# A change to a kernel

A Trainium2 kernel in Tile for eight cores. Each change is traced through the code before it is run; then its result is given, and at the end why.

## The inputs

From the reference program:

~~~python
D_MODEL = 1024
BATCH = 1
SEQ = 256
DEPTH = 2
CTX_LEN = 256
GRID_W = 64
ATTN_WIDTH = D_MODEL // 2
RWKV_WIDTH = D_MODEL - ATTN_WIDTH
ATTN_QK_DIM = 64
ATTN_V_DIM = 2 * ATTN_QK_DIM
ATTN_HEADS = ATTN_WIDTH // ATTN_V_DIM
ROPE_THETA = 10000.0
Q_BLOCK = 128
SUBLN_EPS = 1e-5
RWKV_HEAD = 64
RWKV_HEADS = RWKV_WIDTH // RWKV_HEAD
DECAY_LORA = 32
AAA_LORA = 32
MV_LORA = 32
GATE_LORA = 96
LNX_EPS = 64e-5
IN_SIZES = (ATTN_WIDTH, ATTN_WIDTH, ATTN_WIDTH,
            RWKV_WIDTH, RWKV_WIDTH, RWKV_WIDTH,
            2 * DECAY_LORA, 2 * AAA_LORA, GATE_LORA)
N_IN = sum(IN_SIZES)
D_FF = 2816
N_EXPERTS = 8
TOP_K = 2
D_FF_EXPERT = 3584
NORM_EPS = 1e-6
kernel_name = "hybrid_diffattn_rwkv7_moe_dit"
~~~

The reference program's inputs, by name, type and shape, before any split over the cores:

~~~text
x: bfloat16 [1, 256, 1024]
c: bfloat16 [1, 1024]
ctx: bfloat16 [1, 256, 1024]
c_ctx: bfloat16 [1024]
ada_w: bfloat16 [2, 1024, 6144]
ada_b: bfloat16 [2, 6144]
norm1_g: bfloat16 [2, 1024]
norm2_g: bfloat16 [2, 1024]
w_in: bfloat16 [2, 1024, 3296]
w_out: bfloat16 [2, 1024, 1024]
diff_lambda: bfloat16 [2, 4, 64]
subln_g: bfloat16 [2, 128]
rwkv_mu: bfloat16 [2, 3, 2, 512]
rwkv_w0: bfloat16 [2, 2, 512]
rwkv_w2: bfloat16 [2, 2, 32, 512]
rwkv_a0: bfloat16 [2, 2, 512]
rwkv_a2: bfloat16 [2, 2, 32, 512]
rwkv_v0: bfloat16 [1, 512]
rwkv_v1: bfloat16 [1, 512, 32]
rwkv_v2: bfloat16 [1, 32, 512]
rwkv_g2: bfloat16 [2, 96, 512]
rwkv_k_k: bfloat16 [2, 512]
rwkv_k_a: bfloat16 [2, 512]
rwkv_r_k: bfloat16 [2, 512]
lnx_w: bfloat16 [2, 512]
lnx_b: bfloat16 [2, 512]
ffn_w1: bfloat16 [1, 1024, 2816]
ffn_w3: bfloat16 [1, 1024, 2816]
ffn_w2: bfloat16 [1, 2816, 1024]
router_w: bfloat16 [1, 1024, 8]
exp_w1: bfloat16 [1, 8, 1024, 3584]
exp_w3: bfloat16 [1, 8, 1024, 3584]
exp_w2: bfloat16 [1, 8, 3584, 1024]
final_g: bfloat16 [1024]
~~~

## The kernel

This version passes the check below. Parts that the changes do not touch are left out, as marked.

~~~python
import contextlib
import math
import ml_dtypes
import numpy as np
import concourse.bass as bass
from concourse import mybir
BF = mybir.dt.bfloat16
HF = mybir.dt.float16
F32 = mybir.dt.float32
F32R = mybir.dt.float32r
I32 = mybir.dt.int32
A = mybir.AluOpType
F = mybir.ActivationFunctionType
# ... lines 14 to 39 left out
def _tables():
    p = np.arange(128)
    P, Q = np.meshgrid(p, p, indexing="ij")
    chunk = (P // 64) == (Q // 64)
# ... lines 44 to 57 left out
    iota = np.broadcast_to(np.arange(256), (128, 256))
# ... lines 59 to 79 left out
class Kernel:
# ... lines 81 to 84 left out
        self.tanhs, self.lnset, self.lnlast = [], None, None
    def T(self, pool, shape, dt, tag, bufs=None):
        self.n += 1
        key = (getattr(pool, "name", id(pool)), tag)
        kw = {} if bufs is None else {"bufs": bufs}
        return pool.tile(list(shape), dt, name=f"{tag}_{self.n}", tag=tag, **kw)
    def PS(self, tag, shape=(128, 512), dt=F32, bufs=None):
        bufs = {"n0": 3, "n1": 3}.get(tag, bufs)
        return self.T(self.psum, shape, dt, tag, bufs)
# ... lines 94 to 99 left out
    def gather(self, out, in_):
        self.exchange(out, in_, repeat="R p f -> S p R f")
    def a2a(self, out, in_):
        self.exchange(out, in_, rearrange="R P S F -> S P R F")
# ... lines 104 to 107 left out
    def logexp(self):
        i = self.nc.scalar.preload_act_table_set("natural_log_exp_and_others")
        self.nosync(i, *self.tanhs)
        self.tanhs = []
        self.lnset = i
    def tanh(self, out, in_, **kw):
        i = self.nc.scalar.activation(out=out, in_=in_, func=F.Tanh, **kw)
        self.tanhs.append(i)
        if self.lnlast is not None:
            self.nosync(i, self.lnlast)
        return i
    def rsqrt(self, out, in_, scale, eps):
        bias = 0.0 if eps is None else self.eps[eps][: out.shape[0], :]
        i = self.nc.scalar.activation(out=out, in_=in_, func=F.Ln, scale=scale, bias=bias)
        self.nosync(i, self.lnset)
        self.lnlast = self.nc.scalar.activation(out=out, in_=out, func=F.Exp, scale=-0.5)
    def run(self):
# ... lines 125 to 151 stand in the diff
    def load(self, out, in_, after=None):
        i = self.nc.sync.dma_start(out=out, in_=in_)
        if after is not None:
            self.after(i, after)
        return i
    def after(self, later, earlier, sync=True):
        cls = mybir.DependencyClass.Sync if sync else mybir.DependencyClass.NoSync
        info = mybir.DependencyInfo(cls, mybir.DependencyReason.DATA)
        self.tc.add_manual_dep(later.ins, earlier.ins.name, info, reason="paced load")
    def setup(self):
        nc, ins, per, wp = self.nc, self.ins, self.per, self.wp
        T = self.T
# ... lines 164 to 171 left out
        self.idb = idt[:]
# ... lines 173 to 199 left out
        onesb = T(per, [128, 128], BF, "onesb")
        onesr = T(per, [128, 128], F32R, "onesr")
        idf = T(per, [128, 128], F32, "idf")
        idh = T(per, [128, 128], HF, "idh")
# ... lines 204 to 219 left out
        self.onesr, self.onesb, self.idf, self.idh, self.id2, self.smask = onesr, onesb, idf[:], idh, id2[:], smask
        pc = T(per, [128, 166], F32, "pc")
        pa = self.PS("n0", (128, 32), BF)
# ... lines 223 to 225 left out
        self.g1, self.g2, self.gf = pc[:, 16:32], pc[:, 32:48], pc[:, 48:56]
        sc = T(per, [128, 8, 4], BF, "sc")
        cc = T(per, [128, 2, 8], F32, "cc")
        th = T(per, [128, 2, 8], F32, "cth")
# ... lines 230 to 243 left out
        pa = self.PS("n1", (128, 96), BF)
# ... lines 245 to 256 left out
        cb = T(per, [128, bft.shape[1]], BF, "cb")
        self.load(cb[:], bfd[:], put)
        self.load_head_small(0)
        first = self.embed(xall)
# ... lines 261 to 265 left out
        self.rotm, self.trim, self.iota = cb[:, 1280:1408], cb[:, 1408:1536], cb[:, 1536:1792]
# ... lines 267 to 283 left out
        self.rwt = T(per, [128, 8, 9], BF, "rwt")
        self.load(self.rwt[:, :, 0:8], ins["router_w"][0].rearrange("(k p) n -> p k n", p=128), first)
        self.load(self.rwt[:, :, 8:9], ins["router_w"][0].rearrange("(k p) n -> p k n", p=128)[:, :, bass.ds(pid, 1)], first)
        self.win, self.wo, self.ffn = [w0], [wo0], (f1, f3, f2)
        pa = self.PS("n0", (128, 38), BF)
        nc.tensor.transpose(pa[:], raB[:], self.idb[0:38, 0:38])
        pb = self.PS("n1", (64, 64), BF)
# ... lines 291 to 293 left out
        nc.scalar.copy(out=ph[0:64, :], in_=pb[:, 0:19])
        nc.scalar.copy(out=ph[64:128, :], in_=pb[:, 0:19])
# ... lines 296 to 313 left out
    def setup2(self):
        nc, ins, per, wp, T = self.nc, self.ins, self.per, self.wp, self.T
# ... lines 316 to 324 left out
        self.after(red, self.hlast, sync=False)
# ... lines 326 to 344 left out
        tp = self.PS("pj", (128, 512), BF)
        for q in range(4):
            nc.tensor.transpose(tp[:, q * 128 : q * 128 + 128], wvr[:, q * 128 : q * 128 + 128], self.idb)
        nc.scalar.copy(out=wvt[:].rearrange("p q n -> p (q n)"), in_=tp[:])
# ... lines 349 to 351 left out
        nc.scalar.copy(out=pay2[:, 20:68].bitcast(HF), in_=ep[:, 0:96])
# ... lines 353 to 367 left out
        em = T(self.per, [128, 8, 96], HF, "em")
# ... lines 369 to 373 left out
    def load_layer1(self):
        w, rest = self.load_win(self.wl1, 1)
        rest()
        self.win.append(w)
        wo1 = self.T(self.wl1, [128, 8, 1024], BF, "wo1")
        self.load(wo1[:], self.ins["w_out"][1].rearrange("(k p) n -> p k n", p=128))
# ... lines 380 to 391 stand in the diff
        a = self.T(self.per, [128, 8, 2], F32, f"coef{l}{which}")
        nc.vector.tensor_scalar(out=a[:], in0=M[:, l, 3 * which + 1], scalar1=1.0, scalar2=None, op0=A.add)
        i = nc.vector.tensor_tensor(out=a[:], in0=a[:], in1=g[:, 8 * l : 8 * l + 8].unsqueeze(2).to_broadcast([128, 8, 2]), op=A.mult)
        self.AB[l, which] = (a, M[:, l, 3 * which])
        return i
    def modmm(self, sc, ada, t0, nt, dst):
        nc = self.nc
        ps = self.PS("pj")
# ... lines 400 to 402 left out
        st = self.T(self.per, [128, 12, 4], F32, "mst", 2)
        nc.vector.tensor_copy(out=st[:, 0:nt, :].rearrange("p t c -> p (t c)"), in_=ps[:, 0 : 4 * nt])
        return nc.vector.tensor_tensor(out=dst.rearrange("p (t s) -> p t s", s=2), in0=st[:, 0:nt, 0:2], in1=st[:, 0:nt, 2:4], op=A.add)
    def load_win(self, pool, l, a1=None, a2=None):
        W = self.ins["w_in"][l].rearrange("(k p) n -> p k n", p=128)
# ... lines 408 to 411 left out
        for dst, g in ((256, 4), (384, 5), (128, 3), (0, 0), (64, 1)):
# ... lines 413 to 418 left out
    def load_head_small(self, l):
        nc, ins, per, T = self.nc, self.ins, self.per, self.T
# ... lines 421 to 445 left out
    def embed(self, xall):
        nc, wp, T = self.nc, self.wp, self.T
# ... lines 448 to 458 left out
        for i in range(4):
# ... lines 460 to 463 left out
            tp = self.PS(f"n{i % 2}", (128, 8, 128), HF)
# ... lines 465 to 472 left out
        first = None
        for k in range(8):
            for s in range(2):
# ... lines 476 to 479 left out
                else:
                    x = nc.vector.tensor_scalar(out=o, in0=i, scalar1=a_, scalar2=b_, op0=A.mult, op1=A.add)
                    first = first or x
                    self.hlast = x
        self.h = lambda k, s: hT[:, k, s, :]
        self.hall = lambda k: hT[:, k].rearrange("p s t -> p (s t)")
        return first
    def own_tokens(self):
        nc, T, pid = self.nc, self.T, self.pid
        xown = T(self.adap, [64, 1024], BF, "xown")
        self.load(xown[0:32, :], self.ins["ctx"][0][bass.ds(pid * 32, 32), :], self.hlast)
        self.load(xown[32:64, :], self.ins["x"][0][bass.ds(pid * 32, 32), :], self.hlast)
        X = T(self.per, [128, 8, 64], F32, "X")
        tp = self.PS("pj", (128, 8, 64), BF)
        for k in range(8):
            nc.tensor.transpose(tp[:, k, :], xown[:, k * 128 : k * 128 + 128], self.idb[0:64, 0:64])
        nc.scalar.copy(out=X[:], in_=tp[:])
        self.X = X
    def proj(self, l, c0, m, lo=0, halves=False, tag="pj"):
        nc = self.nc
        ps = self.PS(tag)
        w = self.win[l]
        wt = (lambda k: w[:, k, c0 : c0 + m]) if c0 >= 0 else (lambda k: self.em[:, k, :])
        if halves:
            for s in range(2):
                for k in range(8):
                    nc.tensor.matmul(ps[64 * s : 64 * s + m, 0:256], lhsT=wt(k), rhs=self.h(k, s), start=k == 0, stop=k == 7)
        else:
            for k in range(8):
# ... lines 509 to 515 stand in the diff
            nc.scalar.copy(out=st["qT"][:, 0:256], in_=ps[0:64, 0:256])
        nc.scalar.copy(out=st["kT"][:, 0:256], in_=ps[64:128, 0:256])
        qk = T(wk, [128, 256], HF, "qk")
        nc.scalar.copy(out=qk[:], in_=ps[:, 256:512])
        rp = self.PS("pj")
# ... lines 521 to 527 left out
        yield
        vp = self.proj(l, 672, 128)
        vT = T(wk, [128, 512], HF, "vT")
        nc.scalar.copy(out=vT[:], in_=vp[:])
        yield
        tp = self.PS("pj", (128, 512), HF)
        for i in range(4):
            nc.tensor.transpose(tp[:, i * 128 : i * 128 + 128], vT[:, i * 128 : i * 128 + 128], self.idh)
# ... lines 536 to 542 stand in the diff
        for i in range(2):
            qi = 2 * s + i
            sp = self.PS("pj")
            nc.tensor.matmul(sp[:, 0 : nk * 128], lhsT=st["qT"][:, qi * 128 : qi * 128 + 128], rhs=st["kT"][:, 0 : nk * 128], start=True, stop=True)
            mx = T(wk, [128, 1], F32, "amx", 2)
            v.tensor_reduce(out=mx[:], in_=sp[:, 0 : nk * 128], axis=AX.X, op=A.max)
            v.tensor_scalar(out=mx[:], in0=mx[:], scalar1=-0.125, scalar2=None, op0=A.mult)
            pr = T(wk, [128, 512], HF, "apr", 2)
            sm = T(wk, [128, 1], F32, "asm", 2)
            nc.scalar.activation(out=pr[:, 0 : nk * 128], in_=sp[:, 0 : nk * 128], func=F.Exp, scale=0.125, bias=mx[:], accum_out=sm[:])
            v.reciprocal(out=sm[:], in_=sm[:])
            dg = T(wk, [128, 128], HF, "adg", 2)
            v.tensor_scalar(out=dg[:], in0=self.idf, scalar1=sm[:], scalar2=None, op0=A.mult)
            yield
            tp = self.PS("pj")
            for j in range(nk):
                nc.tensor.matmul(tp[:, j * 128 : j * 128 + 128], lhsT=pr[:, j * 128 : j * 128 + 128], rhs=dg[:], start=True, stop=True)
            pt = T(wk, [128, 512], HF, "apt", 2)
# ... lines 561 to 566 left out
            yield
    def mix(self, ps, rows, l, j, dst, lo=0, hi=512):
        nc, ph, der = self.nc, self.ph, self.der
        c = 6 * l + 2 * j
        nc.scalar.activation(out=dst[:, lo:hi], in_=ps[:rows, lo:hi], func=F.Copy, scale=der[:rows, 3 * l + j : 3 * l + j + 1])
        d3 = dst[:, lo:hi].rearrange("p (s t) -> p s t", t=256)
        p3 = ps[:rows, lo:hi].rearrange("p (s t) -> p s t", t=256)
        nc.vector.scalar_tensor_tensor(out=d3[:, :, 1:256], in0=p3[:, :, 0:255], scalar=ph[:rows, c : c + 1], in1=d3[:, :, 1:256], op0=A.mult, op1=A.add)
        nc.vector.scalar_tensor_tensor(out=d3[:, :, 0:255], in0=p3[:, :, 1:256], scalar=ph[:rows, c + 1 : c + 2], in1=d3[:, :, 0:255], op0=A.mult, op1=A.add)
    def rwkv_prep(self, l, R):
        nc, wk, T = self.nc, self.wk, self.T
        v, ph, der = nc.vector, self.ph, self.der
        g = nc.gpsimd
# ... lines 580 to 586 stand in the diff
        v.tensor_copy(out=lo[64:128, :], in_=psl[64:128, :])
        psk = self.proj(l, 256, 128)
        lp = [self.PS("n0"), self.PS("n1")]
        for j in range(2):
            nc.tensor.matmul(lp[j][:], lhsT=self.lora[l][:, 128 * j : 128 * j + 128], rhs=lo[:], start=True, stop=True)
        sg, tha = W("sg"), W("tha")
        self.tanh(sg[:], lp[0][:], scale=0.5, bias=der[:, 6 + l : 7 + l])
        k = W("k")
        self.mix(psk, 128, l, 1, k)
        self.tanh(tha[:], lp[1][:], scale=0.5, bias=der[:, 8 + l : 9 + l])
        psg = self.proj(l, 576, 96, lo_)
        gs = W("gs", HF, 96)
        self.tanh(gs[:, lo_:], psg[0:96, lo_:], scale=0.5)
# ... lines 600 to 638 left out
        kd, kk = W("kd"), sB
        fa = W("fa")
# ... lines 641 to 643 left out
        bT, kT = W("bT", F32R), W("kT_", F32R)
        bh, kh, ah = W("bh", HF), W("kh", HF), W("ah", HF)
# ... lines 646 to 651 left out
        nc.scalar.copy(out=q4(ah[:]), in_=AR[:, :, 0, :])
# ... lines 653 to 666 left out
        nc.scalar.copy(out=vb[:], in_=vv[:])
# ... lines 668 to 672 left out
        rr = W("rr", HF)
        g.tensor_tensor(out=rr[:, lo_:], in0=r[:, lo_:], in1=kd[:, lo_:], op=A.mult)
        VC = T(wk, [128, 2, 2, 2, 64], HF, "Vt")
        tp = self.PS("n0")
        for i in range(2):
            nc.tensor.matmul(tp[:, i * 256 : i * 256 + 256], lhsT=vb[:, i * 128 : i * 128 + 128], rhs=self.cen, start=True, stop=True)
        nc.scalar.copy(out=VC[:].rearrange("p i c s k -> p (i c s k)"), in_=tp[:])
        V = VC[:, :, 1]
        R["V0"] = VC[:, :, 0]
        R.update(AR=AR, bT=bT, kT=kT, ah=ah, bh=bh, kh=kh, V=V, dPC=dPC, rr=rr, gs=gs)
        R["QT"] = T(wk, [128, 4, 128], HF, "QT")
        R["H"] = T(wk, [128, 8, 64], F32, "Hst")
        R["S"] = T(wk, [128, 9, 64], HF, "Sst")
# ... lines 686 to 692 stand in the diff
        tok = lambda i: slice(256 * s + 128 * i, 256 * s + 128 * i + 128)
        tag = f"n{s}"
        NB = lambda: self.PS(tag)
        na = 2 if need_y else 1
        hs = [slice(0, 64), slice(64, 128)]
        def inter(lhs, rhs, n):
            out = []
            for d in range(2):
                b = NB()
                for i in range(2):
                    mm(b[:, 256 * i : 256 * i + n], lhsT=lhs(hs[d], i), rhs=rhs(hs[d], i), start=True, stop=True)
                out.append(b[:].rearrange("p (i a t) -> p i a t", i=2, a=2))
# ... lines 705 to 729 left out
        tp = self.PS(tag, (128, 2, 384), HF)
# ... lines 731 to 735 left out
        nc.scalar.copy(out=Rt[:, :, :, 0, :].rearrange("p d i k -> p i d k"), in_=tp[:, :, 0:128].rearrange("p i (d k) -> p i d k", d=2))
        nc.scalar.copy(out=BK[:].rearrange("p i b k -> p i (b k)"), in_=tp[:, :, 128:384])
# ... lines 738 to 743 left out
        nc.scalar.copy(out=Rt[:, :, :, 1, :], in_=av[:, 0:256].rearrange("p (d i k) -> p d i k", d=2, i=2))
# ... lines 745 to 770 left out
        ps = NB()
# ... lines 772 to 776 left out
        nc.scalar.copy(out=cat(M), in_=ps[:])
        ps = NB()
# ... lines 779 to 791 left out
        nc.scalar.copy(out=cat(R2), in_=step(R1, R1)[:])
# ... lines 793 to 796 left out
        ps = step(Z, R2)
        WU = T(wk, [128, 2, 2, 2, 64], HF, "WU", 2)
        pw = ps[:].rearrange("p (d i a k) -> p d i a k", d=2, i=2, a=2)
        nc.scalar.copy(out=WU[:, 0].rearrange("p i d k -> p d i k"), in_=pw[:, :, :, 0, :])
# ... lines 801 to 814 left out
        base = 4 * s
# ... lines 816 to 832 left out
        R["seg", s] = (WU, ak, rb)
    def rwkv_chain(self, s, last, R):
        nc = self.nc
        S, H, Sc = R["S"], R["H"], R["Sc"]
        for st in range(4 * s, 4 * s + 4 - last):
            if st == 0:
                nc.vector.tensor_copy(out=S[:, 1, :], in_=H[:, 0, :])
                continue
            ps = self.PS(f"n{s}")
            nc.tensor.matmul(ps[:, 0:64], lhsT=self.BD[:, st, :], rhs=S[:, st, :], start=True, stop=True)
            yield
            nc.vector.tensor_tensor(out=S[:, st + 1, :], in0=ps[:, 0:64], in1=H[:, st, :], op=A.add)
        b = slice(4 * s, 4 * s + 4)
# ... lines 846 to 852 stand in the diff
        n = 2 * len(segs)
        yp = self.PS("n0")
        gp = self.PS("n1")
        V = R["V"]
        for s in segs:
            WU, ak, rb = R["seg", s]
            for i in range(2):
                q = 2 * (s - l) + i
                o = yp[:, q * 64 : q * 64 + 64]
                tk = slice(256 * s + 128 * i, 256 * s + 128 * i + 128)
                mm(gp[:, q * 64 : q * 64 + 64], lhsT=R["gs"][:, tk], rhs=self.gw[l][:], start=True, stop=True)
                mm(gp[:, 256 + q : 257 + q], lhsT=R["rr"][:, tk], rhs=self.rkb[:, l : l + 1], start=True, stop=True)
# ... lines 865 to 872 left out
        nc.scalar.copy(out=rk[:], in_=gp[:, 256 : 256 + n])
        ga = T(wk, [128, n, 64], F32, "yga")
        nc.scalar.copy(out=ga[:].rearrange("p q k -> p (q k)"), in_=gp[:, 0 : 64 * n])
        pre = T(wk, [128, n, 64], F32, "ypre")
# ... lines 877 to 882 left out
        y3 = yp[:, 0 : 64 * n].rearrange("p (q k) -> p q k", k=64)
# ... lines 884 to 886 left out
        nc.scalar.activation(out=sq[:], in_=y3, func=F.Square)
        v.tensor_tensor(out=yc[:], in0=y3, in1=ga[:], op=A.mult)
# ... lines 889 to 891 left out
        ob = T(wk, [128, 2, 2, 64], HF, "yob")
        if l:
            g.memset(ob[:], 0.0)
        v.tensor_tensor(out=ob[:, :, l:2, :].rearrange("p i s k -> p s i k"), in0=yc[:].rearrange("p (s i) k -> p s i k", i=2), in1=pre[:].rearrange("p (s i) k -> p s i k", i=2), op=A.add)
        tp = self.PS("n0", (128, 256), HF)
# ... lines 897 to 911 stand in the diff
            yield from self.attn_proj(l, st)
# ... lines 913 to 933 stand in the diff
        oT = T(pool, [128, 4, na], F32, "oT")
        rv = ra[:].rearrange("p (a m) f -> p a m f", m=2)
        v.scalar_tensor_tensor(out=oT[:], in0=rv[:, :, 1, :], scalar=self.nlam[:, l : l + 1], in1=rv[:, :, 0, :], op0=A.mult, op1=A.add)
        sq = T(pool, [128, 4, na], BF, "osq")
        nc.scalar.activation(out=sq[:], in_=oT[:], func=F.Square)
        yield
        st = self.PS("pj")
        nc.tensor.matmul(st[:, 0 : 4 * na], lhsT=self.onesb[:], rhs=sq[:].rearrange("p a t -> p (a t)"), start=True, stop=True)
        rb = T(pool, [128, 4 * na], F32, "orb")
        self.rsqrt(rb[:], st[:, 0 : 4 * na], 1.0 / 128, 1e-5)
        ob = T(pool, [128, 4, na], HF, "oba")
        v.scalar_tensor_tensor(out=ob[:], in0=oT[:], scalar=self.der[:, 16 + l : 17 + l], in1=rb[:].rearrange("p (a t) -> p a t", a=4), op0=A.mult, op1=A.mult)
        yield
        ps = self.PS("pj")
        w = self.wo[l]
        for d in range(8):
            for k in range(4):
                nc.tensor.matmul(ps[:, d * na : d * na + na], lhsT=w[:, k, d * 128 : d * 128 + 128], rhs=ob[:, k, :], start=k == 0, stop=k == 3)
        for hf in range(2):
            self.resid(pool, l, 2, ps[:, 4 * na * hf : 4 * na * hf + 4 * na], na, hf)
    def wout_rwkv(self, l, pool, rr, na):
        nc, T = self.nc, self.T
        rv = rr[:].rearrange("p (a m) f -> p a m f", m=2)
        ob = T(pool, [128, 4, na], HF, "obr")
        eng = [nc.scalar.copy, nc.vector.tensor_copy, nc.gpsimd.tensor_copy, nc.scalar.copy]
# ... lines 959 to 965 stand in the diff
            for d in range(4):
                for k in range(4):
                    nc.tensor.matmul(ps[:, d * na : d * na + na], lhsT=w[:, 4 + k, (4 * hf + d) * 128 : (4 * hf + d + 1) * 128], rhs=ob[:, k, :], start=k == 0, stop=k == 3)
            self.resid(pool, l, 2, ps[:, 0 : 4 * na], na, hf)
    def seg_bc(self, t, na, hf):
        t = t[:, 4 * hf : 4 * hf + 4, :]
        if na == 64:
            return t.unsqueeze(3).to_broadcast([128, 4, 2, 32])
        return t[:, :, 1:2].to_broadcast([128, 4, 32])
# ... lines 975 to 980 left out
    def resid(self, pool, l, typ, ps, na, hf):
        nc = self.nc
        t = self.T(pool, [128, 4, na], F32, "rsd", 2)
        X = self.xhalf(na, hf)
        psv = ps.rearrange("p (k t) -> p k t", k=4)
        nc.vector.tensor_tensor(out=self.xview(t[:], na), in0=self.xview(psv, na), in1=self.seg_bc(self.M[:, l, typ], na, hf), op=A.mult)
        nc.vector.tensor_tensor(out=X, in0=X, in1=t[:], op=A.add)
    def norm(self, pool, na, a, b, outs):
        nc, T = self.nc, self.T
        ps = self.PS("n0")
        xs = []
        for hf in range(2):
            X = self.xhalf(na, hf)
            sq = T(pool, [128, 4, na], BF, "nsq", 2)
            nc.scalar.activation(out=sq[:], in_=X, func=F.Square)
            x = T(pool, [128, 4, na], F32, "nxs", 2)
            nc.gpsimd.tensor_tensor(out=self.xview(x[:], na), in0=self.xview(X, na), in1=a(hf), op=A.mult)
            xs.append(x)
            for k in range(4):
                nc.tensor.matmul(ps[:, 0:na], lhsT=self.onesb[:], rhs=sq[:, k, :], start=hf == 0 and k == 0, stop=hf == 1 and k == 3)
        rb = T(pool, [128, na], F32, "nrb")
        self.rsqrt(rb[:], ps[:, 0:na], 1.0 / 1024, 1e-6)
        for hf in range(2):
            x = xs[hf]
            nc.vector.tensor_tensor(out=x[:] if b is not None else outs[hf], in0=x[:], in1=rb[:].unsqueeze(1).to_broadcast([128, 4, na]), op=A.mult)
            if b is not None:
                nc.vector.tensor_tensor(out=self.xview(outs[hf], na), in0=self.xview(x[:], na), in1=b(hf), op=A.add)
    def norm_mod(self, pool, l, which, na, outs):
        a, b = self.AB[l, which]
        self.norm(pool, na, lambda hf: self.seg_bc(a[:], na, hf), lambda hf: self.seg_bc(b, na, hf), outs)
    def norm_gather(self, pool, l, which, na, tag):
        h = [self.T(pool, [128, 4, na], HF, f"{tag}s{i}") for i in range(2)]
        H = [self.T(pool, [128, 8, 4, na], HF, f"{tag}g{i}") for i in range(2)]
        self.norm_mod(pool, l, which, na, [x[:] for x in h])
        for i in range(2):
            self.gather(H[i][:].rearrange("p r k t -> p r (k t)"), h[i][:].rearrange("p k t -> p (k t)"))
        return H
    def layer0(self):
        nc, tc, T = self.nc, self.tc, self.T
        with tc.sbuf_pool(name="f0", bufs=1) as pool:
# ... lines 1021 to 1023 left out
            for f in range(3):
                m = 128 if f < 2 else 96
                pa, pb = self.PS("n0"), self.PS("n1")
# ... lines 1027 to 1031 left out
                th = T(pool, [128, 512], F32, "fth", 2)
# ... lines 1033 to 1035 left out
            self.logexp()
            for hf in range(2):
                snd = T(pool, [128, 8, 4, 64], HF, f"fsnd{hf}")
                rcv = T(pool, [128, 8, 4, 64], HF, f"frcv{hf}")
                for d in range(4):
                    ps = self.PS(f"n{d % 2}")
                    for f in range(3):
                        m = 128 if f < 2 else 96
                        nc.tensor.matmul(ps[:], lhsT=f2[:m, f, (4 * hf + d) * 128 : (4 * hf + d + 1) * 128], rhs=g[:m, f, :], start=f == 0, stop=f == 2)
                    (nc.scalar.copy if d % 2 else nc.vector.tensor_copy)(out=snd[:, :, d, :], in_=ps[:].rearrange("p (r t) -> p r t", r=8))
                self.a2a(rcv[:].rearrange("p r d t -> p r (d t)"), snd[:].rearrange("p r d t -> p r (d t)"))
                ps = self.PS("pj")
# ... lines 1048 to 1209 stand in the diff
~~~

## The check

Each version is built for the chip and then run in the instruction-level simulator with its race detector on. The run must end, and the outputs must be finite and agree with the reference within bounds. A version can fail by a data race, a semaphore race, a deadlock, NaN or inf, wrong values, a read of memory that it has not written, or a refusal by the build. The simulator fills memory that was never written with NaN and refuses most reads of bytes that still belong to an earlier tile. Tile gives a tile its slot at its first write; tiles of one tag take their slots in the order in which the code first writes them, while other ready work may be reordered; a deadlock over slots is found when the kernel is built. The race detector takes semaphore waits and drains, with what follows from them, as order. Queue order serves between TensorE's matmuls and transposes, except in the row-tile case below; on another engine it does not order a compute instruction's write after an earlier compute instruction's read, whatever the distance. It also counts as data races, when nothing orders them, two engines on one PSUM bank and 32-partition quadrant, reads included; two matmuls from different row tiles of one tiling mode into one bank and quadrant; and two Pool instructions in which different Q7 cores both read or both write the same 16 partitions, the cores being counted from each operand's start partition. A wait on an engine's compute instruction covers its earlier compute instructions. Most reads of SBUF or PSUM bytes last written under another tensor's name are refused, padding included.

## Change 1, to the kernel above

~~~diff
--- before.py
+++ after.py
@@ -125,27 +125,41 @@
         tc = self.tc
         with tc.sbuf_pool(name="per", bufs=1) as per:
             self.per = per
-            with tc.psum_pool(name="ps", bufs=2) as psum:
-                self.psum = psum
-                with tc.sbuf_pool(name="ffn", bufs=1) as self.ffnp:
-                    with tc.sbuf_pool(name="l0", bufs=1) as self.wp:
-                        adap = tc.sbuf_pool(name="adap", bufs=1, side="right")
-                        self.adap = adap.__enter__()
-                        with tc.sbuf_pool(name="emb", bufs=1) as self.emb:
-                            self.setup()
-                        def between():
-                            self.own_tokens()
-                            self.setup2()
-                            adap.__exit__(None, None, None)
-                            self.wl1 = self.enter(tc.sbuf_pool(name="wl1", bufs=1, side="right"))
-                            self.load_layer1()
+            pscm = tc.psum_pool(name="ps", bufs=2)
+            self.psum = pscm.__enter__()
+            with tc.sbuf_pool(name="ffn", bufs=1) as self.ffnp:
+                with tc.sbuf_pool(name="l0", bufs=1) as self.wp:
+                    adap = tc.sbuf_pool(name="adap", bufs=1, side="right")
+                    self.adap = adap.__enter__()
+                    with tc.sbuf_pool(name="emb", bufs=1) as self.emb:
+                        self.setup()
+                    def between():
+                        self.own_tokens()
+                        self.setup2()
+                        adap.__exit__(None, None, None)
+                        self.wl1 = self.enter(tc.sbuf_pool(name="wl1", bufs=1, side="right"))
+                        self.load_layer1()
+                    with tc.sbuf_pool(name="o0", bufs=1) as op:
                         with tc.sbuf_pool(name="m0", bufs=1) as pool:
-                            self.mixer(0, pool, between)
-                    self.ewp = self.enter(tc.sbuf_pool(name="ewp", bufs=1, side="right"))
-                    self.layer0()
-                self.layer1()
-            self.moe()
-            self.combine()
+                            self.mixer(0, pool, op, between)
+                        self.mixer_out(0, op)
+                self.ewp = self.enter(tc.sbuf_pool(name="ewp", bufs=1, side="right"))
+                self.layer0()
+            with tc.sbuf_pool(name="o1", bufs=1) as op:
+                with tc.sbuf_pool(name="m1", bufs=1) as pool:
+                    H1 = self.norm_gather(pool, 1, 0, 64, "h1")
+                    self.h = lambda k, s: H1[k // 4][:, :, k % 4, 32 * s : 32 * s + 32]
+                    self.hall = lambda k: H1[k // 4][:, :, k % 4, :].rearrange("p r (s t) -> p s r t", s=2)
+                    self.mixer(1, pool, op)
+                with tc.sbuf_pool(name="moe", bufs=1) as self.mp:
+                    self.moe_buffers()
+                    self.mixer_out(1, op)
+                    H3 = self.norm_gather(self.mp, 1, 1, 32, "h3")
+                    pscm.__exit__(None, None, None)
+                    with tc.psum_pool(name="mps", bufs=1) as self.psum:
+                        self.moe(H3)
+                    with tc.psum_pool(name="fps", bufs=1) as self.psum:
+                        self.combine()
             self.stack.close()
     def enter(self, cm):
         return self.stack.enter_context(cm)
@@ -380,12 +394,19 @@
         self.wo.append(wo1)
     def expert_prefetch(self, gate):
         self.ew = [self.ins[f"exp_w{i}"][0, 0] for i in (1, 3, 2)]
-        self.ew1 = []
-        self.msnd = self.T(self.ewp, [128, 8, 8, 32], BF, "msnd")
-        for f in range(5):
-            w = self.T(self.ewp, [128, 8, 512], BF, f"ew1_{f}")
-            self.load(w[:], self.ew[0].rearrange("(k p) n -> p k n", p=128)[:, :, f * 512 : f * 512 + 512], gate)
-            self.ew1.append(w)
+        self.wt = [self.T(self.ewp, [128, 4096], BF, f"ew{j}") for j in range(8)]
+        for j in range(8):
+            self.chunk_load(j, j, gate)
+    def moe_buffers(self):
+        self.wt += [self.T(self.mp, [128, 4096], BF, f"ew{j}") for j in range(8, 15)]
+    def chunk(self, j, slot):
+        w = self.wt[slot][:]
+        return w.rearrange("p (k n) -> p k n", k=4 if j % 3 == 2 else 8)
+    def chunk_load(self, j, slot, gate=None):
+        f, w = divmod(j, 3)
+        src = self.ew[w]
+        src = src[f * 512 : f * 512 + 512, :] if w == 2 else src[:, f * 512 : f * 512 + 512]
+        self.load(self.chunk(j, slot), src.rearrange("(k p) n -> p k n", p=128), gate)
     def coef(self, l, which):
         nc = self.nc
         M, g = self.M, (self.g1, self.g2)[which]
@@ -509,7 +530,7 @@
                 nc.tensor.matmul(ps[:m, lo:512], lhsT=wt(k), rhs=self.hall(k) if lo == 0 else self.h(k, 1), start=k == 0, stop=k == 7)
         return ps
     def attn_proj(self, l, st):
-        nc, wk, T = self.nc, self.wk, self.T
+        nc, wk, T = self.nc, self.sk, self.T
         v = nc.vector
         ps = self.proj(l, 0, 128)
         if l == 0:
@@ -536,7 +557,7 @@
         nc.scalar.copy(out=st["V"][:], in_=tp[:])
         yield
     def attn(self, l, st, s, snd):
-        nc, wk, T = self.nc, self.wk, self.T
+        nc, wk, T = self.nc, self.sk, self.T
         v = nc.vector
         nk = 2 if s == 0 else 4
         off = 32 * s if l == 0 else 0
@@ -580,7 +601,8 @@
         lo_ = 256 * l
         p0 = 2 * l
         def W(tag, dt=F32, rows=128, n=512):
-            return T(wk, [rows, n], dt, tag, 1)
+            return T(wk if tag in keep else self.pk, [rows, n], dt, tag, 1)
+        keep = {"bT", "kT_", "bh", "kh", "ah", "kd", "fa", "rr", "gs"}
         psl = self.proj(l, 448, 128)
         lo = W("lo", HF)
         self.tanh(lo[0:64, :], psl[0:64, :])
@@ -686,7 +708,7 @@
         R["Sc"] = T(wk, [128, 8, 64], HF, "Sct")
         g.memset(R["S"][:, 0, :], 0.0)
     def rwkv_seg(self, l, s, need_y, R):
-        nc, wk, T = self.nc, self.wk, self.T
+        nc, wk, T = self.nc, self.sk, self.T
         v = nc.vector
         mm = nc.tensor.matmul
         V, AR = R["V"], R["AR"]
@@ -846,7 +868,7 @@
         nc.scalar.copy(out=Sc[0:64, b, :], in_=S[0:64, b, :])
         nc.vector.tensor_copy(out=Sc[64:128, b, :], in_=S[64:128, b, :][:, ::-1, :])
     def rwkv_out(self, l, R, snd):
-        nc, wk, T = self.nc, self.wk, self.T
+        nc, wk, T = self.nc, self.sk, self.T
         v, g = nc.vector, nc.gpsimd
         mm = nc.tensor.matmul
         segs = range(l, 2)
@@ -897,15 +919,16 @@
         for i in range(2):
             nc.tensor.transpose(tp[:, i * 128 : i * 128 + 128], ob[:, i].rearrange("p s k -> p (s k)"), self.idh)
         nc.scalar.copy(out=snd[:], in_=tp[:].rearrange("p (r t) -> p r t", t=32))
-    def mixer(self, l, pool, between=None):
-        nc, T = self.nc, self.T
+    def mixer(self, l, pool, op, between=None):
+        nc, T, tc = self.nc, self.T, self.tc
         self.wk = pool
         na = 64 if l == 0 else 32
-        sa, ra = T(pool, [128, 8, na], HF, "sa"), T(pool, [128, 8, na], HF, "ra")
-        sr, rr = T(pool, [128, 8, 32], HF, "sr"), T(pool, [128, 8, 32], HF, "rrc")
+        sa, ra = T(op, [128, 8, na], HF, "sa"), T(op, [128, 8, na], HF, "ra")
+        self.sr = T(op, [128, 8, 32], HF, "sr")
         st = dict(qT=T(pool, [64, 512], HF, "qT"), kT=T(pool, [64, 512], HF, "kT"), V=T(pool, [128, 4, 128], HF, "Vat"))
         R = {}
-        self.rwkv_prep(l, R)
+        with tc.sbuf_pool(name=f"pk{l}", bufs=1) as self.pk:
+            self.rwkv_prep(l, R)
         if between is not None:
             between()
         def attn_all():
@@ -913,21 +936,25 @@
             for s in range(l, 2):
                 yield from self.attn(l, st, s, sa)
             self.a2a(ra[:], sa[:])
-            yield from self.wout_attn(l, pool, ra, na)
+            yield from self.wout_attn(l, op, ra, na)
         def seg(s):
             yield from self.rwkv_seg(l, s, s >= l, R)
             if s == 0:
                 yield from self.rwkv_chain(0, 0, R)
-        gens = [seg(0), seg(1), attn_all()]
-        while gens:
-            for x in list(gens):
-                if next(x, gens) is gens:
-                    gens.remove(x)
-        for _ in self.rwkv_chain(1, 1, R):
-            pass
-        self.rwkv_out(l, R, sr)
-        self.a2a(rr[:], sr[:])
-        self.wout_rwkv(l, pool, rr, na)
+        with tc.sbuf_pool(name=f"sk{l}", bufs=1) as self.sk:
+            gens = [seg(0), seg(1), attn_all()]
+            while gens:
+                for x in list(gens):
+                    if next(x, gens) is gens:
+                        gens.remove(x)
+            for _ in self.rwkv_chain(1, 1, R):
+                pass
+            self.rwkv_out(l, R, self.sr)
+    def mixer_out(self, l, op):
+        na = 64 if l == 0 else 32
+        rr = self.T(op, [128, 8, 32], HF, "rrc")
+        self.a2a(rr[:], self.sr[:])
+        self.wout_rwkv(l, op, rr, na)
     def wout_attn(self, l, pool, ra, na):
         nc, T = self.nc, self.T
         v = nc.vector
@@ -959,7 +986,9 @@
         for s in range(l, 2):
             o = 32 * (s - l)
             for m in range(2):
-                eng[2 * s + m](out=ob[64 * m : 64 * m + 64, :, o : o + 32], in_=rv[64 * s : 64 * s + 64, :, m, :])
+                x = eng[2 * s + m](out=ob[64 * m : 64 * m + 64, :, o : o + 32], in_=rv[64 * s : 64 * s + 64, :, m, :])
+        if l:
+            self.chunk_load(8, 8, x)
         w = self.wo[l]
         for hf in range(2):
             ps = self.PS("pj")
@@ -1048,162 +1077,155 @@
                 for r in range(8):
                     nc.tensor.matmul(ps[:, 0:256], lhsT=self.idb, rhs=rcv[:, r].rearrange("p d t -> p (d t)"), start=r == 0, stop=r == 7)
                 self.resid(pool, 0, 5, ps[:, 0:256], 64, hf)
-    def layer1(self):
-        T = self.T
-        with self.tc.sbuf_pool(name="m1", bufs=1) as wk:
-            H1 = self.norm_gather(wk, 1, 0, 64, "h1")
-            self.h = lambda k, s: H1[k // 4][:, :, k % 4, 32 * s : 32 * s + 32]
-            self.hall = lambda k: H1[k // 4][:, :, k % 4, :].rearrange("p r (s t) -> p s r t", s=2)
-            self.mixer(1, wk)
-            self.h3 = T(self.per, [128, 8, 32], HF, "h3")
-            self.norm_mod(wk, 1, 1, 32, [self.h3[:, 0:4, :], self.h3[:, 4:8, :]])
-    def moe(self):
-        tc, nc, T = self.tc, self.nc, self.T
-        with tc.sbuf_pool(name="moe", bufs=1) as mp, tc.psum_pool(name="mps", bufs=1) as psum:
-            self.mp, self.psum = mp, psum
-            v = nc.vector
-            mm = nc.tensor.matmul
-            self.pre = [self.expert_load(f) for f in range(4)]
-            H = T(mp, [128, 8, 8, 32], HF, "mH")
-            self.gather(H[:].rearrange("p r k t -> p r (k t)"), self.h3[:].rearrange("p k t -> p (k t)"))
-            htm = T(mp, [128, 2, 1024], HF, "htm")
-            Hk = T(mp, [128, 2, 8, 128], HF, "Hk")
-            for t in range(2):
-                (v if t else nc.gpsimd).tensor_copy(out=Hk[:, t].rearrange("p k (r t) -> p k r t", r=4), in_=H[:, 4 * t : 4 * t + 4].rearrange("p r k t -> p k r t"))
-            lp = self.PS("t")
-            for t in range(2):
-                for k in range(8):
-                    mm(lp[:, 16 * t : 16 * t + 9], lhsT=Hk[:, t, k, :], rhs=self.rwt[:, k, :], start=k == 0, stop=k == 7)
-            lg = T(mp, [128, 2, 9], F32, "lg")
-            v.tensor_copy(out=lg[:], in_=lp[:, 0:32].rearrange("p (t e) -> p t e", t=2)[:, :, 0:9])
-            for t in range(2):
-                tp = self.PS("t", (128, 1024), HF)
-                for k in range(8):
-                    nc.tensor.transpose(tp[:, k * 128 : k * 128 + 128], Hk[:, t, k, :], self.idh)
-                nc.scalar.copy(out=htm[:, t, :], in_=tp[:])
-            mx = T(mp, [128, 2, 8], F32, "mx")
-            for t in range(2):
-                v.max(out=mx[:, t, :], in_=lg[:, t, 0:8])
-            sel = T(mp, [128, 2], F32, "sel")
-            selb = T(mp, [128, 2], BF, "selb")
-            v.tensor_tensor(out=sel[:], in0=lg[:, :, 8], in1=mx[:, :, 1], op=A.is_ge)
-            v.tensor_copy(out=selb[:], in_=sel[:])
-            pp = self.PS("t")
-            mm(pp[:, 0:1], lhsT=self.trim, rhs=selb[:, 0:1], start=True, stop=True)
-            mm(pp[:, 1:2], lhsT=self.onesb[:], rhs=selb[:, 0:1], start=True, stop=False)
-            mm(pp[:, 1:2], lhsT=self.trim, rhs=selb[:, 1:2], start=False, stop=True)
-            mm(pp[:, 2:3], lhsT=self.onesb[:], rhs=selb[:, 0:1], start=True, stop=False)
-            mm(pp[:, 2:3], lhsT=self.onesb[:], rhs=selb[:, 1:2], start=False, stop=True)
-            pos = T(mp, [128, 2], F32, "pos")
-            v.tensor_copy(out=pos[:], in_=pp[:, 0:2])
-            cnt = T(mp, [128, 1], I32, "cnt")
-            v.tensor_copy(out=cnt[:], in_=pp[:, 2:3])
-            ex = T(mp, [128, 2, 2], F32, "ex")
-            v.tensor_tensor(out=ex[:, 0, :], in0=lg[:, :, 8], in1=mx[:, :, 0], op=A.subtract)
-            v.tensor_tensor(out=ex[:, 1, :], in0=mx[:, :, 1], in1=mx[:, :, 0], op=A.subtract)
-            nc.scalar.activation(out=ex[:], in_=ex[:], func=F.Exp)
-            cb = T(mp, [128, 2], F32, "cmb")
-            v.tensor_scalar(out=cb[:], in0=ex[:, 1, :], scalar1=1.0, scalar2=None, op0=A.add)
-            v.reciprocal(out=cb[:], in_=cb[:])
-            v.tensor_tensor(out=cb[:], in0=cb[:], in1=ex[:, 0, :], op=A.mult)
-            PM = T(mp, [128, 2, 256], HF, "PM")
-            PW = T(mp, [128, 2, 256], HF, "PW")
-            for t in range(2):
-                v.tensor_scalar(out=PM[:, t, :], in0=self.iota, scalar1=pos[:, t : t + 1], scalar2=sel[:, t : t + 1], op0=A.is_equal, op1=A.mult)
-                v.tensor_scalar(out=PW[:, t, :], in0=PM[:, t, :], scalar1=cb[:, t : t + 1], scalar2=None, op0=A.mult)
-            snd = self.msnd
-            self.experts(0, htm, PM, PW, snd)
-            n = nc.values_load(cnt[0:1, 0:1], min_val=0, max_val=256) if hasattr(nc, "values_load") else None
-            if n is not None:
-                with tc.If(n > 128):
-                    self.experts(1, htm, PM, PW, snd)
-            self.snd = snd
-    def combine(self):
-        self.logexp()
-        nc, T, tc, snd = self.nc, self.T, self.tc, self.snd
+    def moe(self, H):
+        tc, nc, T, mp = self.tc, self.nc, self.T, self.mp
+        v = nc.vector
         mm = nc.tensor.matmul
-        with tc.sbuf_pool(name="fin", bufs=1) as mp, tc.psum_pool(name="fps", bufs=1) as psum:
-            self.psum = psum
-            rcv = T(mp, [128, 8, 8, 32], BF, "mrcv")
-            self.a2a(rcv[:].rearrange("p r d t -> p r (d t)"), snd[:].rearrange("p r d t -> p r (d t)"))
-            ps = self.PS("t")
-            for r in range(8):
-                mm(ps[:, 0:256], lhsT=self.idb, rhs=rcv[:, r].rearrange("p d t -> p (d t)"), start=r == 0, stop=r == 7)
-            for hf in range(2):
-                self.resid(mp, 1, 5, ps[:, 128 * hf : 128 * hf + 128], 32, hf)
-            fin = T(mp, [128, 8, 32], F32, "fin")
-            gf = lambda hf: self.gf[:, 4 * hf : 4 * hf + 4].unsqueeze(2).to_broadcast([128, 4, 32])
-            self.norm(mp, 32, gf, None, [fin[:, 0:4, :], fin[:, 4:8, :]])
-            ot = T(mp, [32, 1024], BF, "ot")
-            for hf in range(2):
-                tp = self.PS("t", (32, 512), F32)
-                for k in range(4):
-                    nc.tensor.transpose(tp[:, k * 128 : k * 128 + 128], fin[:, 4 * hf + k, :], self.idf)
-                nc.scalar.copy(out=ot[:, 512 * hf : 512 * hf + 512], in_=tp[:])
-            OT = T(mp, [32, 8, 1024], BF, "OT")
-            self.gather(OT[:], ot[:])
-            nc.sync.dma_start(out=self.out[0].rearrange("(r p) d -> p r d", p=32), in_=OT[:])
-    def expert_load(self, f):
-        T, mp = self.T, self.mp
-        a1, a3, a2 = self.ew
-        if f < 5:
-            w1 = self.ew1[f]
-        else:
-            w1 = T(mp, [128, 8, 512], BF, "ew1", 1)
-            self.load(w1[:], a1.rearrange("(k p) n -> p k n", p=128)[:, :, f * 512 : f * 512 + 512])
-        w3 = T(mp, [128, 8, 512], BF, "ew3", 4)
-        w2 = T(mp, [128, 4, 1024], BF, "ew2", 4)
-        self.load(w3[:], a3.rearrange("(k p) n -> p k n", p=128)[:, :, f * 512 : f * 512 + 512])
-        self.load(w2[:], a2[f * 512 : f * 512 + 512, :].rearrange("(k p) n -> p k n", p=128))
-        return w1, w3, w2
-    def experts(self, ps_, htm, PM, PW, snd):
+        Hk = T(mp, [128, 8, 256], HF, "Hk")
+        for i in range(2):
+            v.tensor_copy(out=Hk[:, 4 * i : 4 * i + 4, :].rearrange("p k (r t) -> p r k t", r=8), in_=H[i][:])
+        Hv = lambda t, k: Hk[:, k, 128 * t : 128 * t + 128]
+        lp = self.PS("y2")
+        for t in range(2):
+            for k in range(8):
+                mm(lp[:, 16 * t : 16 * t + 9], lhsT=Hv(t, k), rhs=self.rwt[:, k, :], start=k == 0, stop=k == 7)
+        lg = T(mp, [128, 2, 9], F32, "lg")
+        first = v.tensor_copy(out=lg[:], in_=lp[:, 0:32].rearrange("p (t e) -> p t e", t=2)[:, :, 0:9])
+        for j in range(9, 15):
+            self.chunk_load(j, j, first)
+        htm = T(mp, [128, 2, 1024], HF, "htm")
+        for t in range(2):
+            tp = self.PS(f"y{t}", (128, 1024), HF)
+            for k in range(8):
+                nc.tensor.transpose(tp[:, k * 128 : k * 128 + 128], Hv(t, k), self.idh)
+            nc.scalar.copy(out=htm[:, t, :], in_=tp[:])
+        mx = T(mp, [128, 2, 8], F32, "mx")
+        for t in range(2):
+            v.max(out=mx[:, t, :], in_=lg[:, t, 0:8])
+        sel = T(mp, [128, 2], F32, "sel")
+        selb = T(mp, [128, 2], BF, "selb")
+        v.tensor_tensor(out=sel[:], in0=lg[:, :, 8], in1=mx[:, :, 1], op=A.is_ge)
+        v.tensor_copy(out=selb[:], in_=sel[:])
+        pp = self.PS("y3")
+        mm(pp[:, 0:1], lhsT=self.trim, rhs=selb[:, 0:1], start=True, stop=True)
+        mm(pp[:, 1:2], lhsT=self.onesb[:], rhs=selb[:, 0:1], start=True, stop=False)
+        mm(pp[:, 1:2], lhsT=self.trim, rhs=selb[:, 1:2], start=False, stop=True)
+        mm(pp[:, 2:3], lhsT=self.onesb[:], rhs=selb[:, 0:1], start=True, stop=False)
+        mm(pp[:, 2:3], lhsT=self.onesb[:], rhs=selb[:, 1:2], start=False, stop=True)
+        pos = T(mp, [128, 2], F32, "pos")
+        cnt = T(mp, [128, 1], I32, "cnt")
+        v.tensor_copy(out=cnt[:], in_=pp[:, 2:3])
+        v.tensor_copy(out=pos[:], in_=pp[:, 0:2])
+        n = nc.values_load(cnt[0:1, 0:1], min_val=0, max_val=256)
+        ex = T(mp, [128, 2, 2], F32, "ex")
+        v.tensor_tensor(out=ex[:, 0, :], in0=lg[:, :, 8], in1=mx[:, :, 0], op=A.subtract)
+        v.tensor_tensor(out=ex[:, 1, :], in0=mx[:, :, 1], in1=mx[:, :, 0], op=A.subtract)
+        e = nc.scalar.activation(out=ex[:], in_=ex[:], func=F.Exp)
+        self.lnlast = e
+        cb = T(mp, [128, 2], F32, "cmb")
+        v.tensor_scalar(out=cb[:], in0=ex[:, 1, :], scalar1=1.0, scalar2=None, op0=A.add)
+        v.reciprocal(out=cb[:], in_=cb[:])
+        v.tensor_tensor(out=cb[:], in0=cb[:], in1=ex[:, 0, :], op=A.mult)
+        PM = T(mp, [128, 2, 256], HF, "PM")
+        PW = T(mp, [128, 2, 256], HF, "PW")
+        for t in range(2):
+            v.tensor_scalar(out=PM[:, t, :], in0=self.iota, scalar1=pos[:, t : t + 1], scalar2=sel[:, t : t + 1], op0=A.is_equal, op1=A.mult)
+        for t in range(2):
+            v.tensor_scalar(out=PW[:, t, :], in0=PM[:, t, :], scalar1=cb[:, t : t + 1], scalar2=None, op0=A.mult)
+        self.snd = [T(mp, [128, 8, 4, 32], BF, f"msnd{i}") for i in range(2)]
+        with tc.If(n > 112) as cmp:
+            self.experts(0, 192, htm, PM, PW)
+            with tc.If(n > 192):
+                self.experts(192, 64, htm, PM, PW, again=True)
+        with cmp.Else():
+            self.experts(0, 112, htm, PM, PW)
+    def experts(self, base, n, htm, PM, PW, again=False):
         nc, T, mp = self.nc, self.T, self.mp
         v = nc.vector
         mm = nc.tensor.matmul
-        sl = slice(128 * ps_, 128 * ps_ + 128)
-        PT = T(mp, [128, 256], HF, "PT")
-        tp = self.PS("t", (128, 256), HF)
-        for t in range(2):
-            nc.tensor.transpose(tp[:, t * 128 : t * 128 + 128], PW[:, t, sl], self.idh)
-        nc.scalar.copy(out=PT[:], in_=tp[:])
-        hs = T(mp, [128, 8, 128], HF, "hs")
+        blocks = [(o, min(128, n - o)) for o in range(0, n, 128)]
+        per = 4 if n <= 128 else 2
+        hs = T(mp, [128, 8, n], HF, f"hs{n}")
+        for k0 in range(0, 8, per):
+            gp = self.PS("g", bufs=4)
+            for k in range(per):
+                for t in range(2):
+                    mm(gp[:, k * n : k * n + n], lhsT=htm[:, t, (k0 + k) * 128 : (k0 + k + 1) * 128], rhs=PM[:, t, base : base + n], start=t == 0, stop=t == 1)
+            (nc.scalar.copy if k0 % (2 * per) else v.tensor_copy)(out=hs[:, k0 : k0 + per, :], in_=gp[:, 0 : per * n].rearrange("p (k t) -> p k t", k=per))
+        PT = []
+        for b, (o, m) in enumerate(blocks):
+            tp = self.PS(f"y{b}", (128, 256), HF)
+            for t in range(2):
+                nc.tensor.transpose(tp[:m, t * 128 : t * 128 + 128], PW[:, t, base + o : base + o + m], self.idh)
+            pt = T(mp, [128, 256], HF, f"PT{b}")
+            nc.scalar.copy(out=pt[:m], in_=tp[:m])
+            PT.append(pt)
+        y = [[self.PS(f"y{2 * b + hf}") for hf in range(2)] for b in range(len(blocks))]
+        for f in range(7):
+            slot = [(3 * f + i) % 15 for i in range(3)]
+            if again:
+                for i in range(3):
+                    self.chunk_load(3 * f + i, slot[i])
+            w1, w3, w2 = (self.chunk(3 * f + i, slot[i]) for i in range(3))
+            for m0 in range(0, 4, per):
+                pa, pb = self.PS("g", bufs=4), self.PS("g", bufs=4)
+                for w, ps in ((w1, pa), (w3, pb)):
+                    for m in range(per):
+                        for k in range(8):
+                            mm(ps[:, m * n : m * n + n], lhsT=w[:, k, (m0 + m) * 128 : (m0 + m + 1) * 128], rhs=hs[:, k, :], start=k == 0, stop=k == 7)
+                th = T(mp, [128, 448], F32, "eth", 2)
+                pn = per * n
+                self.tanh(th[:, 0:pn], pa[:, 0:pn], scale=0.5)
+                v.scalar_tensor_tensor(out=th[:, 0:pn], in0=th[:, 0:pn], scalar=1.0, in1=pa[:, 0:pn], op0=A.add, op1=A.mult)
+                gb = T(mp, [128, 448], BF, "egb", 2)
+                v.scalar_tensor_tensor(out=gb[:, 0:pn], in0=th[:, 0:pn], scalar=0.5, in1=pb[:, 0:pn], op0=A.mult, op1=A.mult)
+                for m in range(per):
+                    for b, (o, c) in enumerate(blocks):
+                        for hf in range(2):
+                            mm(y[b][hf][:c, :], lhsT=gb[:, m * n + o : m * n + o + c], rhs=w2[:, m0 + m, hf * 512 : hf * 512 + 512], start=f == 0 and m0 + m == 0, stop=f == 6 and m0 + m == 3)
+            if not again and f < 2:
+                for i in range(3):
+                    self.chunk_load(15 + 3 * f + i, 3 * f + i)
+        ys = []
+        for b, (o, c) in enumerate(blocks):
+            t = T(mp, [128, 1024], BF, f"eys{b}")
+            nc.scalar.copy(out=t[:c, 0:512], in_=y[b][0][:c, :])
+            v.tensor_copy(out=t[:c, 512:1024], in_=y[b][1][:c, :])
+            ys.append(t)
+        for k in range(4):
+            op = self.PS("g", bufs=4)
+            for i in range(2):
+                for b, (o, c) in enumerate(blocks):
+                    mm(op[:, 256 * i : 256 * i + 256], lhsT=ys[b][:c, (2 * k + i) * 128 : (2 * k + i + 1) * 128], rhs=PT[b][:c], start=b == 0, stop=b == len(blocks) - 1)
+            dst = self.snd[k // 2][:, :, 2 * (k % 2) : 2 * (k % 2) + 2, :]
+            src = op[:].rearrange("p (k r t) -> p r k t", k=2, r=8)
+            if again:
+                for i in range(2):
+                    v.tensor_tensor(out=dst[:, :, i], in0=src[:, :, i], in1=dst[:, :, i], op=A.add)
+            else:
+                (nc.scalar.copy if k % 2 else v.tensor_copy)(out=dst, in_=src)
+    def combine(self):
+        self.logexp()
+        nc, T, tc, mp = self.nc, self.T, self.tc, self.mp
+        mm = nc.tensor.matmul
+        rcv = [T(mp, [128, 8, 4, 32], BF, f"mrcv{i}") for i in range(2)]
         for hf in range(2):
-            gp = self.PS("g", bufs=4)
+            self.a2a(rcv[hf][:].rearrange("p r d t -> p r (d t)"), self.snd[hf][:].rearrange("p r d t -> p r (d t)"))
+        for hf in range(2):
+            ps = self.PS(f"c{hf}")
+            for r in range(8):
+                mm(ps[:, 0:128], lhsT=self.idb, rhs=rcv[hf][:, r].rearrange("p d t -> p (d t)"), start=r == 0, stop=r == 7)
+            self.resid(mp, 1, 5, ps[:, 0:128], 32, hf)
+        fin = T(mp, [128, 8, 32], BF, "fin")
+        gf = lambda hf: self.gf[:, 4 * hf : 4 * hf + 4].unsqueeze(2).to_broadcast([128, 4, 32])
+        self.norm(mp, 32, gf, None, [fin[:, 0:4, :], fin[:, 4:8, :]])
+        ot = T(mp, [32, 1024], BF, "ot")
+        for hf in range(2):
+            tp = self.PS(f"t{hf}", (32, 512), BF)
             for k in range(4):
-                for t in range(2):
-                    mm(gp[:, k * 128 : k * 128 + 128], lhsT=htm[:, t, (4 * hf + k) * 128 : (4 * hf + k + 1) * 128], rhs=PM[:, t, sl], start=t == 0, stop=t == 1)
-            v.tensor_copy(out=hs[:, 4 * hf : 4 * hf + 4, :], in_=gp[:].rearrange("p (k t) -> p k t", k=4))
-        y = [self.PS("y0"), self.PS("y1")]
-        for f in range(7):
-            if ps_ == 0 and f < 4:
-                w1, w3, w2 = self.pre[f]
-            else:
-                w1, w3, w2 = self.expert_load(f)
-            pa, pb = self.PS("g", bufs=4), self.PS("g", bufs=4)
-            for w, ps in ((w1, pa), (w3, pb)):
-                for k in range(8):
-                    mm(ps[:], lhsT=hs[:, k, :], rhs=w[:, k, :], start=k == 0, stop=k == 7)
-            th = T(mp, [128, 512], F32, "eth", 2)
-            self.tanh(th[:], pa[:], scale=0.5)
-            v.scalar_tensor_tensor(out=th[:], in0=th[:], scalar=1.0, in1=pa[:], op0=A.add, op1=A.mult)
-            gb = T(mp, [128, 512], BF, "egb", 2)
-            v.scalar_tensor_tensor(out=gb[:], in0=th[:], scalar=0.5, in1=pb[:], op0=A.mult, op1=A.mult)
-            tp = self.PS("t", (128, 512), BF)
-            for i in range(4):
-                nc.tensor.transpose(tp[:, i * 128 : i * 128 + 128], gb[:, i * 128 : i * 128 + 128], self.idb)
-            gT = T(mp, [128, 512], BF, "egT", 2)
-            nc.scalar.copy(out=gT[:], in_=tp[:])
-            for i in range(4):
-                for hf in range(2):
-                    mm(y[hf][:], lhsT=gT[:, i * 128 : i * 128 + 128], rhs=w2[:, i, hf * 512 : hf * 512 + 512], start=f == 0 and i == 0, stop=f == 6 and i == 3)
-        ys = T(mp, [128, 1024], BF, "eys")
-        nc.scalar.copy(out=ys[:, 0:512], in_=y[0][:])
-        v.tensor_copy(out=ys[:, 512:1024], in_=y[1][:])
-        for k in range(8):
-            op = self.PS("g", bufs=4)
-            mm(op[:, 0:256], lhsT=ys[:, k * 128 : k * 128 + 128], rhs=PT[:], start=True, stop=True)
-            src = op[:, 0:256].rearrange("p (r t) -> p r t", r=8)
-            if ps_ == 0:
-                (nc.scalar.copy if k % 2 else v.tensor_copy)(out=snd[:, :, k, :], in_=src)
-            else:
-                v.tensor_tensor(out=snd[:, :, k, :], in0=src, in1=snd[:, :, k, :], op=A.add)
+                nc.tensor.transpose(tp[:, k * 128 : k * 128 + 128], fin[:, 4 * hf + k, :], self.idb)
+            (nc.vector.tensor_copy if hf else nc.scalar.copy)(out=ot[:, 512 * hf : 512 * hf + 512], in_=tp[:])
+        with tc.sbuf_pool(name="fin", bufs=1) as fp:
+            OT = T(fp, [32, 8, 1024], BF, "OT")
+            self.gather(OT[:], ot[:])
+            nc.sync.dma_start(out=self.out[0].rearrange("(r p) d -> p r d", p=32), in_=OT[:])
~~~

### Trace

1. Hunks in order.
 - `run`: the PSUM pool `ps` is opened by hand and closed before `moe`. New pools `o0`/`o1` lie under `m0`/`m1`; `moe` opens inside `o1`, and `mps` and `fps` follow each other inside `moe`.
 - `expert_prefetch`, `moe_buffers`, `chunk`, `chunk_load`: 15 weight slots of [128, 4096] BF, 8 in `ewp` and 7 in `moe`.
 - `attn_proj`, `attn`, `rwkv_seg`, `rwkv_out`: temporaries move to `sk`. `rwkv_prep`: all `W` tags outside `keep` move to `pk`.
 - `mixer`, `mixer_out`: `sa`, `ra`, `sr`, `rrc` move to `op`; the second exchange is split off.
 - `wout_rwkv`: load of chunk 8 after the last copy into `ob`.
 - `moe`, `experts`, `combine`: passes of 112, 192 or 192+64 rows, new PSUM tags, halves for `msnd`/`mrcv`, BF `fin`, `OT` in a pool `fin` inside `moe`.

2. PSUM banks. In `mps`, `y0` to `y3` have one buffer each and `g` has 4: 8 banks. `fps` has `c0`, `c1`, `n0` (3 by `PS`), `t0`, `t1`: 7. `(128, 1024), HF` is 2048 bytes, one bank. Column widths in `g`: 4·112 = 448, 2·192 = 384, 4·64 = 256; each fits 512.

3. Could a `start` clear another open group? In `pa`, group m finishes its eight k before m+1 starts, so the cleared bits belong to finished sums. `y[b][hf]` has its own bank, starting at `f == 0 and m0 + m == 0` and stopping at f = 6, m = 3. In `op`, i = 0 ends before i = 1. All closed by loop order; the PSUM rule that `first_mm` clears bits and not data covers the finished columns.

4. Is a slot reused too early? f = 0 reads slots 0, 1, 2, then `self.chunk_load(15 + 3 * f + i, 3 * f + i)` writes chunks 15–17 there; f = 1 puts 18–20 in 3–5. f = 4 reads 12–14; f = 5 gives 15 % 15 = 0, f = 6 gives 3. The chunks match. The overwrite is of the same tile, so the tracked read-then-write dependency orders it. With `again`, every f reloads its three slots first, also tracked. Chunk 20 is rows 3072 to 3584 of w2, inside 3584.

5. Who writes each slot before its read? Chunks 0–7 by `expert_prefetch`, 8 in `wout_rwkv` under `if l`, 9–14 in `moe`. `moe_buffers()` precedes `mixer_out(1, op)`, so `self.wt[8]` exists. The caller of `expert_prefetch` is left out, but its name and argument are unchanged.

6. Partial rows. n = 192 gives blocks (0, 128) and (128, 64). `ys[1][:64]` with `PT[1][:64]` starts at partition 0, as does block 0, so both matmuls into `op` start on row 0. Block 1 of `y` writes 64 partitions and is read back with `[:c]`. For 112 rows, `tp[:m]` is copied with `[:m]`. No unwritten row is read.

7. Does a tile in `pk` outlive its pool? `R.update(AR=AR, bT=bT, kT=kT, ah=ah, bh=bh, kh=kh, V=V, dPC=dPC, rr=rr, gs=gs)`: `bT`, `kT_`, `bh`, `kh`, `ah`, `rr`, `gs` are in `keep`; `V` comes from `VC` in `wk`. The creation of `AR` and `dPC` is in left-out lines, so nothing is concluded about them.

8. Operand legality. `fin` is BF, `idb` is BF, and the transposes write a BF PSUM tile in even, contiguous runs. `PM` and `PW` are formed from SBUF. `v.tensor_tensor(out=dst..., in0=src..., in1=dst...)` has one PSUM input. These are legal.

9. Does SBUF hold the last phase? At `with tc.sbuf_pool(name="fin", bufs=1) as fp`, these pools are open: `per`, `o1`, `moe`, `fin`, and on the right `wl1` and `ewp`, held until `self.stack.close()`. Formerly `fin` opened after `moe` had closed. Bytes per partition:
 - `ewp`: 8 · 8192 = 65536.
 - `wl1`: `wo1` is 16384. The w_in tile must reach column 672 + 128 = 800, so 8·800·2 = 12800. Together 29184.
 - `moe` weights: 7 · 8192 = 57344.
 - `moe` norm and gather: h3s 512, h3g 4096, nsq 512, nxs 1024, nrb 128 = 6272.
 - `moe` routing: Hk 4096, htm 4096, PM and PW 2048, small tiles about 350 = 10590.
 - `moe` experts: msnd 4096; hs192, hs112, hs64 3072 + 1792 + 1024 = 5888; PT 1024; eth 3584; egb 1792; eys 4096 = 20480.
 - `moe` combine: mrcv 4096, rsd 1024, fin 512, ot 2048 = 7680.
 - `fin`: OT 8·1024·2 = 16384.
 - `o1`: sa, ra, sr, rrc 2048; oT 512, osq 256, orb 512, oba 256, rsd 1024, obr 256 = 4864.

10. Sum: 65536 + 29184 = 94720; `moe` 57344 + 6272 + 10590 + 20480 + 7680 = 102366; plus 16384 and 4864 gives 218334. The Trainium skill puts trn2 at 224 KiB per partition, about 208 KiB (212992) usable after the descriptor scratch. The sum is over by 5342 before `per` is counted.

11. Could the scratch be free? Printed `per` tiles: onesb 256, onesr 512, idf 512, idh 256, pc 664, sc, cc and cth 192, cb at least 3584, rwt 144, em 1536, X 2048, four coefs 256, mst 384 = 10344. The total is then 228678, 698 below the full 229376, with `id2`, `smask`, `lora`, `gw`, `ph`, `der`, `M` and others uncounted. Even that reading has practically no room.

12. Can tiles share bytes? `wl1` is needed by `mixer_out(1, op)` and is not closed after it. Without `OT` the sum plus printed `per` is 212294, so `OT` is what decides.

13. Weighing. Banks, slot rotation, accumulation groups and partial blocks close. The space overrun is certain on every schedule and is met when addresses are assigned, before simulation. The remaining doubt is how the pools place their memory, and the left-out lines. The forecast is that the build refuses the kernel for lack of SBUF space in the final phase.

Verdict before the run: the build refuses it (chance of passing: 27 in 100).

### Result

The version was refused by the build.

~~~text
ValueError: Not enough space for pool "moe" with 99.96875 kb per partition, max_allocated=0 in MemoryType.SB. There was 90.03125 kb per partition left
Pool allocated at kernel.py:154
~~~

## Trying a fix

Steps 9 and 10 found it. Their `moe` total of 102366 bytes is the message's 99.96875 kb; 90.03125 kb remain. Step 12 errs in blaming `OT`: `moe` alone lacks 9.9375 kb, and `fin` would add 16.

~~~diff
--- before.py
+++ after.py
@@ -152,12 +152,14 @@
                     self.hall = lambda k: H1[k // 4][:, :, k % 4, :].rearrange("p r (s t) -> p s r t", s=2)
                     self.mixer(1, pool, op)
-                with tc.sbuf_pool(name="moe", bufs=1) as self.mp:
+                with tc.sbuf_pool(name="moe", bufs=1) as self.mw:
                     self.moe_buffers()
                     self.mixer_out(1, op)
-                    H3 = self.norm_gather(self.mp, 1, 1, 32, "h3")
+                    with tc.sbuf_pool(name="hg", bufs=1) as hp:
+                        H3 = self.norm_gather(hp, 1, 1, 32, "h3")
+                        Hk = self.moe_tokens(H3)
                     pscm.__exit__(None, None, None)
-                    with tc.psum_pool(name="mps", bufs=1) as self.psum:
-                        self.moe(H3)
-                    with tc.psum_pool(name="fps", bufs=1) as self.psum:
+                    with tc.sbuf_pool(name="rt", bufs=1) as self.mp, tc.psum_pool(name="mps", bufs=1) as self.psum:
+                        self.moe(Hk)
+                    with tc.sbuf_pool(name="cmb", bufs=1) as self.mp, tc.psum_pool(name="fps", bufs=1) as self.psum:
                         self.combine()
             self.stack.close()
@@ -399,5 +401,5 @@
             self.chunk_load(j, j, gate)
     def moe_buffers(self):
-        self.wt += [self.T(self.mp, [128, 4096], BF, f"ew{j}") for j in range(8, 15)]
+        self.wt += [self.T(self.mw, [128, 4096], BF, f"ew{j}") for j in range(8, 15)]
     def chunk(self, j, slot):
         w = self.wt[slot][:]
@@ -1078,11 +1080,13 @@
                     nc.tensor.matmul(ps[:, 0:256], lhsT=self.idb, rhs=rcv[:, r].rearrange("p d t -> p (d t)"), start=r == 0, stop=r == 7)
                 self.resid(pool, 0, 5, ps[:, 0:256], 64, hf)
-    def moe(self, H):
+    def moe_tokens(self, H):
+        Hk = self.T(self.mw, [128, 8, 256], HF, "Hk")
+        for i in range(2):
+            self.nc.vector.tensor_copy(out=Hk[:, 4 * i : 4 * i + 4, :].rearrange("p k (r t) -> p r k t", r=8), in_=H[i][:])
+        return Hk
+    def moe(self, Hk):
         tc, nc, T, mp = self.tc, self.nc, self.T, self.mp
         v = nc.vector
         mm = nc.tensor.matmul
-        Hk = T(mp, [128, 8, 256], HF, "Hk")
-        for i in range(2):
-            v.tensor_copy(out=Hk[:, 4 * i : 4 * i + 4, :].rearrange("p k (r t) -> p r k t", r=8), in_=H[i][:])
         Hv = lambda t, k: Hk[:, k, 128 * t : 128 * t + 128]
         lp = self.PS("y2")
@@ -1133,5 +1137,5 @@
         for t in range(2):
             v.tensor_scalar(out=PW[:, t, :], in0=PM[:, t, :], scalar1=cb[:, t : t + 1], scalar2=None, op0=A.mult)
-        self.snd = [T(mp, [128, 8, 4, 32], BF, f"msnd{i}") for i in range(2)]
+        self.snd = [T(self.mw, [128, 8, 4, 32], BF, f"msnd{i}") for i in range(2)]
         with tc.If(n > 112) as cmp:
             self.experts(0, 192, htm, PM, PW)
~~~

With 92192 bytes left, `moe` keeps 65536. Adding `hg` gives 71808, `rt` about 88416, `cmb` with `fin` 91264, a margin of 928. The pools nest cleanly, so space should close. The first refusal hid everything later: a simulator race, reused collective bytes, or `AR` and `dPC` in `pk` if the left-out lines put them there. These leave real doubt. Chance of passing: 50 in 100.

The patched version passed the check.

The run confirms that the pools fit and that the check finds no race in bytes reused between them; it was not run on a chip. The patch cures the fault and keeps the 15 weight slots. It gives up overlap: tiles of `rt` must wait for the last uses in `hg`, and those of `cmb` and `fin` for `rt`. The margin of 928 is computed, not reported.

## Why change 1 failed

The rule that decides the case comes from the message: a pool's whole need must fit in what the open pools leave.

Before the change, two lifetimes were kept apart. The temporaries of the last `norm_mod` lived in `m1`, closed before `moe` opened, and the tiles of `combine` lived in `fin`, opened after `moe` had closed. `ewp` was also smaller: five weight tiles and `msnd`, 45056 bytes, against 65536 now.

On a chip. The build refuses this version, so no program exists and nothing reaches a chip.

The trace in hindsight. The forecast was right. Step 9 decided it: its total for `moe`, 102366 bytes, is 2 bytes below the build's figure, since 99.96875 kb is 102368 bytes and not 102366 as the text before the patch has it; "about 350" for the small tiles is 352 once each is padded to 32 bytes.

Step 12 is false: "`OT` is what decides". `fin` is a separate pool, and `moe` is 10176 bytes short without it. The 212294 behind that claim left out the uncounted `per` tiles, which step 11 had named.

The second overrun, `OT` inside an open `moe`, was never reached alone. The patched version still nests `fin` with `OT` inside `moe`, and it fits there because the gather, routing and expert tiles in `hg` and `rt` are closed by then.

To carry over. When a change opens a large pool inside others that stay open, sum that pool by tag, each tag's largest tile times its buffers, and compare it with what the open pools leave, before adding any pool nested in it.
